# A change to a kernel

A Trainium2 kernel in Tile. Each change is traced through the code before it is run; then its result is given, and at the end why.

## The inputs

From the reference program:

~~~python
D_MODEL = 1024
BATCH = 1
SEQ = 2048
DEPTH = 1
D_MIX = 2 * D_MODEL
D_ATT = D_MIX // 2
ATT_HEAD_DIM = 64
ATT_HEADS = D_ATT // ATT_HEAD_DIM
ATT_STEPS = 128
DILATIONS = (1, 4, 16)
D_SSM = D_MIX - D_ATT
SSM_HEAD_DIM = 64
SSM_HEADS = D_SSM // SSM_HEAD_DIM
SSM_GROUPS = 2
SSM_STATE = 128
CONV_WIDTH = 4
CHUNK = 128
D_CONV = D_SSM + 2 * SSM_GROUPS * SSM_STATE
D_IN_PROJ = 4 * D_ATT + D_SSM + D_CONV + SSM_HEADS
SPLITS = (D_ATT, 2 * D_ATT, 3 * D_ATT, 4 * D_ATT, 4 * D_ATT + D_SSM, 4 * D_ATT + D_SSM + D_CONV)
NORM_EPS = 1e-5
kernel_name = 'hybrid_dilated_attn_ssd_block'
_drawn_inputs = setup_inputs
def setup_inputs(seed: int = 0) -> dict:
    key = jax.random.key(seed)
    ks = jax.random.split(key, 14)
    beta = (8.0 * DEPTH) ** -0.25
    f32 = jnp.float32
    x = jax.random.normal(ks[0], (BATCH, SEQ, D_MODEL), f32)
    col_scale = np.ones((D_IN_PROJ,), np.float32)
    col_scale[2 * D_ATT:3 * D_ATT] = beta
    col_scale[4 * D_ATT + D_SSM:4 * D_ATT + 2 * D_SSM] = beta
    w_in = jax.random.normal(ks[1], (DEPTH, D_MODEL, D_IN_PROJ), f32) * (D_MODEL ** -0.5) * jnp.asarray(col_scale)
    conv_w = jax.random.normal(ks[2], (DEPTH, CONV_WIDTH, D_CONV), f32) * (CONV_WIDTH ** -0.5)
    conv_b = 0.02 * jax.random.normal(ks[3], (DEPTH, D_CONV), f32)
    dt0 = jnp.exp(jax.random.uniform(ks[4], (DEPTH, SSM_HEADS), f32, math.log(1e-3), math.log(1e-1)))
    dt_bias = dt0 + jnp.log(-jnp.expm1(-dt0))
    a_log = jnp.log(jax.random.uniform(ks[5], (DEPTH, SSM_HEADS), f32, 1.0, 16.0))
    d_skip = 1.0 + 0.1 * jax.random.normal(ks[6], (DEPTH, SSM_HEADS), f32)
    att_norm_g = 1.0 + 0.1 * jax.random.normal(ks[7], (DEPTH, D_ATT), f32)
    ssm_norm_g = 1.0 + 0.1 * jax.random.normal(ks[8], (DEPTH, D_SSM), f32)
    w_out = jax.random.normal(ks[9], (DEPTH, D_MIX, D_MODEL), f32) * (D_MIX ** -0.5) * beta
    ln_g = 1.0 + 0.1 * jax.random.normal(ks[10], (DEPTH, D_MODEL), f32)
    ln_b = 0.02 * jax.random.normal(ks[11], (DEPTH, D_MODEL), f32)
    return {'x': x, 'w_in': w_in, 'conv_w': conv_w, 'conv_b': conv_b, 'dt_bias': dt_bias,
            'a_log': a_log, 'd_skip': d_skip, 'att_norm_g': att_norm_g, 'ssm_norm_g': ssm_norm_g,
            'w_out': w_out, 'ln_g': ln_g, 'ln_b': ln_b}
def setup_inputs(seed=0):
    import zlib
    import numpy as np
    out = dict(_drawn_inputs(seed))
    spreads = {}
    factors = {'conv_b': 3.806, 'ln_b': 2.849, 'd_skip': 2.683}
    for name, (base, spread) in spreads.items():
        noise = np.random.default_rng([zlib.crc32(name.encode()), seed]).standard_normal(out[name].shape)
        drawn = base * np.exp(spread * noise) if base else spread * noise
        out[name] = __import__('jax').numpy.asarray(drawn.astype(out[name].dtype))
    for name, factor in factors.items():
        out[name] = (out[name] * factor).astype(out[name].dtype)
    return out
~~~

## The kernel

This version passes the check below. Parts that the changes do not touch are left out, as marked.

~~~python
from contextlib import ExitStack
import numpy as np
import concourse.bass as bass
import concourse.tile as tile
from concourse import mybir
from concourse._compat import with_exitstack
F32 = mybir.dt.float32
F32R = mybir.dt.float32r
AF = mybir.ActivationFunctionType
OP = mybir.AluOpType
PSUM = bass.MemoryType.PSUM
DRAM = bass.MemoryType.DRAM
S = 2048
D = 1024
NR = 16
NJ = 128
BIG = 1.0e30
EPS = 1e-5
RR = [4 * (r % 4) + r // 4 for r in range(NR)]
OPTS = dict(schedule_with_timeline_sim=True)
ALPHA = float(np.float32(2.0 ** 0.25))
@with_exitstack
def hybrid_layer(ctx, tc, xT, xc, w52, wv, convw, convb, dtb, alog, dskp, gcol, wout,
                 lng, lnb, tabs, cst, out):
    nc = tc.nc
    def dap(t, off, ap):
        return bass.AP(tensor=t.tensor, offset=t.offset + off, ap=ap)
    ORDER = [*range(8, 16), *range(8)]
    consts = ctx.enter_context(tc.tile_pool(name="consts", bufs=1))
    dram = ctx.enter_context(tc.tile_pool(name="scr", bufs=1, space=DRAM))
    def dtile(name, shape):
        return dram.tile(shape, F32, name=name, tag=name)
# ... lines 33 to 53 left out
    ident = consts.tile([128, 128], F32, name="ident")
    one = consts.tile([128, 1], F32, name="one")
    nc.gpsimd.memset(one, 1.0)
    epst = consts.tile([128, 1], F32, name="epst")
    nc.gpsimd.memset(epst, EPS)
    gc = consts.tile([128, 16], F32, name="gc")
    def evac(i, o, a):
        if i % 2:
            nc.vector.tensor_copy(o, a)
        else:
            nc.scalar.copy(o, a)
    LEFT = ("B11", "T1", "B21", "T2", "B22", "T4", "T3")
    with ExitStack() as c1:
        sm = c1.enter_context(tc.tile_pool(name="sm", bufs=1))
        pp = c1.enter_context(tc.tile_pool(name="pp", bufs=5, space=PSUM))
        ss = c1.enter_context(tc.tile_pool(name="ss", bufs=3, space=PSUM))
        tri = sm.tile([128, 128], F32, name="tri")
        cw = sm.tile([128, 12, 4], F32, name="cw")
        cb = sm.tile([128, 12], F32, name="cb")
        dsk = sm.tile([128, 8], F32, name="dsk")
        def sums_load(pool, p, k):
            r = [pool.tile([128, 1024], F32, name="st", bufs=4 if p == 0 else 2) for _ in range(2)]
            for h in range(2):
                kk = k + 4 * h
                nc.sync.dma_start(r[h], xT[kk * 128:(kk + 1) * 128, p * 1024:(p + 1) * 1024])
            return r
        def sums_part(pool, p, k, r, c):
            b11, b12, b21, b22 = r[0][:, 0:512], r[0][:, 512:1024], r[1][:, 0:512], r[1][:, 512:1024]
            nm, o, a, b = (("T1", b11, b12, b11), ("T3", b12, b22, b12), ("T2", b22, b22, b11),
                           ("T4", b21, b22, b21))[c]
            nc.vector.tensor_tensor(o, a, b, op=OP.subtract)
            t = pool.tile([128, 2, 512], F32R, name="to", bufs=6 if p == 0 else 2)
            nc.scalar.copy(t[:, 0], o)
            nc.vector.tensor_tensor(t[:, 1], o, t[:, 0].bitcast(F32), op=OP.subtract)
            nc.sync.dma_start(dap(d_T[p, nm], k * 512, [[2048, 128], [128 * 2048, 2], [1, 512]]), t.bitcast(F32))
        def split_w(e, hf, raw, t, store=True):
            g = gc[:, e:e + 1]
            nc.scalar.activation(t[:, 0], raw, AF.Copy, scale=g)
            nc.vector.scalar_tensor_tensor(t[:, 1], raw, g, t[:, 0].bitcast(F32), op0=OP.mult, op1=OP.subtract)
            put_w = lambda queue: queue.dma_start(d_wo[e][:, :, hf * 512:hf * 512 + 512], t.bitcast(F32))
            if store:
                put_w(nc.sync)
            else:
                after(2, lambda: put_w(nc.gpsimd))
        with tc.tile_pool(name="ts", bufs=1, reuse_waits="tile") as ts, \
                tc.tile_pool(name="xp", bufs=1, reuse_waits="tile") as xp, \
                tc.tile_pool(name="vp", bufs=1, side="right", reuse_waits="tile") as vp:
            xh, xl = [[None, None] for k in range(8)], [[None, None] for k in range(8)]
            for i in range(2):
                for k in range(8):
                    xh[k][i] = xp.tile([128, 1024], F32R, name=f"xh{k}_{i}")
                    xl[k][i] = xp.tile([128, 1024], F32R, name=f"xl{k}_{i}")
            vw = {}
            COLS = ((0, 256), (256, 256), (512, 256), (768, 272))
            def load_v(pc, k):
                c0, w = COLS[pc]
                vh, vl = [vp.tile([128, 272], F32R, name=f"v{p}{k}")[:, 0:w] for p in "hl"]
                raw = vp.tile([128, 272], F32, name="vraw", bufs=5)[:, 0:w]
                nc.sync.dma_start(raw, wv[:, k, c0:c0 + w])
                nc.scalar.copy(vh, raw)
                nc.gpsimd.tensor_tensor(vl, raw, vh.bitcast(F32), op=OP.subtract)
                vw[k] = (vh, vl)
            def v_mm(ps, pc, r, k):
                s = slice(r % 8 * NJ, r % 8 * NJ + NJ)
                h, l = xh[k][r // 8][:, s], xl[k][r // 8][:, s]
                ps = ps[:, 0:COLS[pc][1]]
                nc.tensor.matmul(ps, h, vw[k][0], start=(k == 0), stop=False)
                nc.tensor.matmul(ps, h, vw[k][1], start=False, stop=False)
                nc.tensor.matmul(ps, l, vw[k][0], start=False, stop=(k == 7))
            vts = {}
            dtj = vp.tile([128, 256], F32, name="dtj")
            def v_out(ps, pc, r):
                c0, w = COLS[pc][0], 256
                if pc == 3:
                    nc.vector.tensor_copy(dtj[:, 16 * r:16 * r + 16], ps[:, w:w + 16])
                r4, s4 = r // 4, r % 4
                if s4 == 0:
                    vts[0] = vp.tile([128, 4, 256], F32, name="vt", bufs=2)
                vt = vts[0]
                evac(r, vt[:, s4, :], ps[:, 0:w])
                if s4 == 3:
                    nc.sync.dma_start(dap(d_v[0], r4 * 4 * 128 * D + c0, [[D, 128], [128 * D, 4], [1, w]]), vt)
            def load_x(k, i):
                st = ts.tile([128, 1024], F32, name="st", bufs=4)
                for s in [slice(0, 512), slice(512, 1024)] if k == i == 0 else [slice(0, 1024)]:
                    nc.sync.dma_start(st[:, s], xT[k * 128:(k + 1) * 128, i * 1024:(i + 1) * 1024][:, s])
                    nc.scalar.copy(xh[k][i][:, s], st[:, s])
                    nc.vector.tensor_tensor(xl[k][i][:, s], st[:, s], xh[k][i].bitcast(F32)[:, s],
                                            op=OP.subtract)
            def quarters(p):
                for k in range(4):
                    for nm, kk, s in (("B11", k, 0), ("B21", k + 4, 0), ("B22", k + 4, 512)):
                        for a, x in enumerate((xh, xl)):
                            nc.sync.dma_start(d_T[p, nm][a][:, k], x[kk][p].bitcast(F32)[:, s:s + 512])
            for pc in range(4):
                for i in range(2):
                    pst = [pp.tile([128, 512], F32, name="pp") for _ in range(5)]
                    pst += [ss.tile([128, 512], F32, name="ss") for _ in range(3)]
# ... lines 152 to 174 left out
                if pc > 1:
                    for e in range(4 * pc - 8, 4 * pc - 4):
                        raw = ts.tile([128, 1024], F32, name="st", bufs=4)
                        nc.sync.dma_start(raw, wout[e * 128:(e + 1) * 128])
                        for hf in range(2):
                            split_w(e, hf, raw[:, 512 * hf:512 * hf + 512],
                                    ts.tile([128, 2, 512], F32R, name="to", bufs=6))
            nc.sync.dma_start(d_dt.rearrange("j r h -> j (r h)"), dtj)
        wp = c1.enter_context(tc.tile_pool(name="wp", bufs=7, reuse_waits="tile"))
        wr = c1.enter_context(tc.tile_pool(name="wr", bufs=7, reuse_waits="tile"))
        tp = c1.enter_context(tc.tile_pool(name="tp", bufs=1, reuse_waits="tile"))
        ev = c1.enter_context(tc.tile_pool(name="ev", bufs=6, reuse_waits="tile"))
        def token_side(p):
            T = []
            def step(nm):
                def f():
                    T.append([tp.tile([128, 4, 512], F32R, name=f"T{nm}{x}") for x in "hl"])
                    for a, t in enumerate(T[-1]):
                        nc.gpsimd.dma_start(t.rearrange("p k t -> p (k t)"),
                                            d_T[p, nm][a].rearrange("p k t -> p (k t)"))
                return f
            return T, [step(nm) for nm in LEFT]
        def column_load(ct0, ct1, queue=nc.gpsimd, part=False):
            q = {}
            def load(nm, ct, h):
                q[nm] = wr.tile([128, 4, 128], F32, name="wr")
                queue.dma_start(q[nm], w52[ct][:, 4 * h:4 * h + 4, :])
            def first():
                q["S1"] = wr.tile([128, 4, 128], F32, name="wr")
                load("A11", ct0, 0)
            if part:
                return q, [lambda: load("A11", ct0, 0), lambda: load("A12", ct0, 1), lambda: load("A22", ct1, 1)]
            return q, [first, lambda: load("A12", ct0, 1), lambda: load("A22", ct1, 1), lambda: load("A21", ct1, 0)]
        SUMS = (1, 3, 4, 6)
        def column_side(q, save=None):
            W = []
            tt = lambda o, a, b, op=OP.subtract: nc.vector.tensor_tensor(q[o], q[a], q[b], op=op)
            def slot():
                W.append(wp.tile([128, 2, 4, 128], F32R, name="w"))
            def two(i, nm):
                t = W[i]
                nc.scalar.copy(t[:, 0], q[nm])
                nc.gpsimd.tensor_tensor(t[:, 1], q[nm], t[:, 0].bitcast(F32), op=OP.subtract)
                if save is not None and i in SUMS:
                    nc.sync.dma_start(d_wc[save, i], t.bitcast(F32).rearrange("p a k c -> p (a k c)"))
            def sums():
                tt("S1", "A21", "A22", OP.add)
                tt("A21", "A11", "A21")
# ... lines 223 to 227 left out
        def column_reload(u, q):
            W = []
            def step(i):
                t = wp.tile([128, 2, 4, 128], F32R, name="w")
                if i in SUMS:
                    nc.gpsimd.dma_start(t.rearrange("p a k c -> p (a k c)"), d_wc[u, i])
                else:
                    nm = {0: "A11", 2: "A12", 5: "A22"}[i]
                    nc.scalar.copy(t[:, 0], q[nm])
                    nc.gpsimd.tensor_tensor(t[:, 1], q[nm], t[:, 0].bitcast(F32), op=OP.subtract)
                W.append(t)
            return W, [lambda: None] + [lambda i=i: step(i) for i in range(7)]
        later, count = {}, [0]
        def after(n, f):
            later.setdefault(count[0] + n, []).append(f)
        def flush():
            while later.get(count[0]):
                later[count[0]].pop(0)()
            count[0] += 1
        def products(W, T, fin, to=None):
            def mm(ps, i, start=True):
                w, (th, tl) = W[i], T[i]
                for k in range(4):
                    nc.tensor.matmul(ps, w[:, 0, k], th[:, k], start=start and k == 0, stop=False,
                                     skip_group_check=not start)
                    nc.tensor.matmul(ps, w[:, 0, k], tl[:, k], start=False, stop=False,
                                     skip_group_check=not start)
                    nc.tensor.matmul(ps, w[:, 1, k], th[:, k], start=False, stop=(k == 3),
                                     skip_group_check=not start)
            def keep(ps):
                e = ev.tile([128, 512], F32, name="ev")
                nc.scalar.copy(e, ps)
                return e
            def put(ci, q, a, e, op=OP.add):
                if to:
                    v = lambda x: x.rearrange("p (s j) -> p s j", j=NJ)
                    nc.vector.tensor_tensor(to(ci, q), v(a), v(e), op=op)
                else:
                    nc.vector.tensor_tensor(e, a, e, op=op)
                after(1, lambda: fin(ci, q, e))
            pa, pd, pc, pb = [pp.tile([128, 512], F32, name="pp") for _ in range(4)]
# ... lines 269 to 290 left out
        def fin_z(p, i):
            def f(ci, q, e):
                nc.scalar.activation(e, e, AF.Silu)
                s = 512 * (2 * p + q)
                nc.sync.dma_start(d_za[i + ci][:, s:s + 512], e)
            return f
        def fin_qk(p, i, scale):
            dh, dl = (d_kh, d_kl) if scale == 1.0 else (d_qh, d_ql)
            def f(ci, q, e):
                hi = ev.tile([128, 512], F32R, name="ev")
                nc.scalar.activation(hi, e, AF.Copy, scale=scale)
                nc.vector.scalar_tensor_tensor(e, e, scale, hi.bitcast(F32), op0=OP.mult, op1=OP.subtract)
                s = slice(512 * (2 * p + q), 512 * (2 * p + q) + 512)
                nc.sync.dma_start(dh[i + ci][:, s], hi.bitcast(F32))
                nc.sync.dma_start(dl[i + ci][:, s], e)
            return f
        def fin_zs(p, i):
            t = cp.tile([128, 16, 2, 8, 8], F32, name="ez", bufs=1)
            def f(ci, q, e):
                nc.scalar.activation(t[:, :, ci, 4 * q:4 * q + 4].rearrange("p n r j -> p r n j"),
                                     e.rearrange("p (r n j) -> p r n j", r=4, j=8), AF.Silu)
                if (ci, q) == (1, 0):
                    nc.sync.dma_start(dap(d_zs[i // 4], 256 * p + i % 4 * 64,
                                          [[512, 128], [128 * 512, 16], [1, 128]]),
                                      t.rearrange("p n c r j -> p n (c r j)"))
            return f
        def fin_u(i):
            def f(ci, q, e):
                nc.sync.dma_start(d_cu[i + ci][:, q], e)
            return f
        def conv_tile(i, U):
            u = cp.tile([128, 19, NJ], F32, name="U", bufs=2)
            for tb in range(2):
                nc.gpsimd.dma_start(u[:, 3 + tb:19:4, :], d_cu[i][:, tb].rearrange("p (s j) -> p s j", j=NJ))
            nc.gpsimd.dma_start(u[:, 0, 1:NJ], d_cu[i][:, 1, 3 * NJ:4 * NJ - 1])
            nc.gpsimd.memset(u[:, 0:3, 0:1], 0.0)
            U.append(u)
        def conv_fin(i, U):
            def f(ci, q, e):
                nc.vector.tensor_copy(U[ci][:, 1 + q, 1:NJ], U[ci][:, 17 + q, 0:NJ - 1])
                if (ci, q) in ((1, 0), (0, 1)):
                    for n, g in enumerate(conv_steps(U[ci], i + ci)):
                        after((0, 1, 2, 3, 5)[n] + 4 * ci, g)
            return f
        def conv_steps(U, i):
            acc = []
            def first():
                acc.append(cp.tile([128, NR, NJ], F32, name="acc", bufs=1))
                nc.scalar.activation(acc[0], U[:, 0:16, :], AF.Copy, scale=cw[:, i, 0:1])
            def tap(j):
                return lambda: nc.vector.scalar_tensor_tensor(acc[0], U[:, j:j + 16, :], cw[:, i, j:j + 1], acc[0],
                                                              op0=OP.mult, op1=OP.add)
# ... lines 343 to 356 left out
        dts = sm.tile([128, 16, 16], F32, name="dts")
        cs = sm.tile([128, 16, 16], F32, name="cs")
        een = sm.tile([128, 16, 16], F32, name="een")
        dec = sm.tile([128, 16, 16], F32, name="dec")
        def decays(dp):
            ones = dp.tile([128, 128], F32, name="ones")
            nc.gpsimd.memset(ones, 1.0)
            dtbt = dp.tile([128, 16], F32, name="dtbt")
            nc.sync.dma_start(dtbt, dtb)
            al = dp.tile([128, 16], F32, name="al")
            nc.sync.dma_start(al, alog)
            bb = lambda a: a[:, None, :].to_broadcast([128, 16, 16])
            v3 = lambda a: a.rearrange("p (n h) -> p n h", h=16)
            xr = dp.tile([128, 16, 16], F32, name="xr")
            for r in range(NR):
                nc.sync.dma_start(xr[8 * r:8 * r + 8], dap(d_dt, r * 16, [[256, 8], [2048, 16], [1, 16]]))
            yield
            nc.vector.tensor_tensor(xr, xr, bb(dtbt), op=OP.add)
            u = dp.tile([128, 16, 16], F32, name="u")
            nc.scalar.activation(u, xr, AF.Abs)
            nc.scalar.activation(u, u, AF.Exp, scale=-1.0)
            z = dp.tile([128, 16, 16], F32, name="z")
            nc.vector.tensor_scalar(z, u, 2.0, None, op0=OP.add)
            nc.vector.reciprocal(z, z)
            nc.vector.tensor_tensor(z, z, u, op=OP.mult)
            z2 = dp.tile([128, 16, 16], F32, name="z2")
            nc.vector.tensor_tensor(z2, z, z, op=OP.mult)
            h = dp.tile([128, 16, 16], F32, name="h")
            nc.vector.tensor_scalar(h, z2, 2.0 / 17, 2.0 / 15, op0=OP.mult, op1=OP.add)
            for m in (13, 11, 9, 7, 5, 3, 1):
                nc.vector.tensor_tensor(h, h, z2, op=OP.mult)
                nc.vector.tensor_scalar(h, h, 2.0 / m, None, op0=OP.add)
            nc.vector.tensor_tensor(h, h, z, op=OP.mult)
            nc.vector.tensor_scalar(xr, xr, 0.0, None, op0=OP.max)
            nc.vector.tensor_tensor(dts, xr, h, op=OP.add)
            nc.scalar.activation(al, al, AF.Exp)
            nc.vector.tensor_scalar(al, al, -1.0, None, op0=OP.mult)
            adt = dp.tile([128, 16, 16], F32, name="adt")
            nc.vector.tensor_tensor(adt, dts, bb(al), op=OP.mult)
            yield
            pc = ss.tile([128, 512], F32, name="ss")
            a2 = adt.rearrange("p n h -> p (n h)")
            nc.tensor.matmul(pc[:, 0:256], tri, a2, start=True, stop=True)
            nc.tensor.matmul(pc[:, 256:512], ones, a2, start=True, stop=True)
            nc.vector.tensor_copy(cs, v3(pc[:, 0:256]))
            nc.vector.tensor_tensor(een, v3(pc[:, 256:512]), cs, op=OP.subtract)
            nc.scalar.activation(een, een, AF.Exp)
            nc.scalar.activation(dec, v3(pc[:, 256:512]), AF.Exp)
            yield
            pt2 = ss.tile([128, 512], F32, name="ss")
            for i in range(2):
                nc.tensor.transpose(pt2[:, i * 128:(i + 1) * 128],
                                    cs.rearrange("p n h -> p (n h)")[:, i * 128:(i + 1) * 128], ident)
            cst2 = dp.tile([128, 2, 128], F32, name="cst2")
            nc.vector.tensor_copy(cst2, pt2[:, 0:256].rearrange("p (i l) -> p i l", l=128))
            nc.sync.dma_start(dap(d_cs, 0, [[128, 128], [128 * 128, 2], [1, 128]]), cst2)
        def copy_v(d, b):
            o = (b % 4 * 512 + b // 4 * 32, 8 * b)[d - 1]
            nc.gpsimd.dma_start(d_v[d][b], dap(d_v[0], o * D, [[128 * D, (4, 16)[d - 1]], [D, (32, 8)[d - 1]], [1, D]]))
        b64 = lambda a, n, g: a[:, n, 8 * g:8 * g + 8][:, :, None].to_broadcast([128, 8, 64])
        h64 = lambda a: a.rearrange("p (h e) -> p h e", e=64)
        v4 = lambda a: a.rearrange("p (c l) -> p c l", l=128)
        def ssd_load(n, g):
            A = dict(n=n, g=g)
            A["csb"] = csb = sd.tile([128, 8, 128], F32, name="csb", bufs=1)
            A["xs"] = xs = sd.tile([128, 4, 128], F32, name="xs", bufs=2)
            nc.scalar.dma_start(xs, d_xs[g][n])
            A["bc"] = bc = sd.tile([128, 2, 128], F32, name="bc", bufs=2)
            nc.scalar.dma_start(bc, d_bc[g][:, n])
            nc.scalar.dma_start(csb, dap(d_cs, (n * 16 + g * 8) * 128, [[0, 128], [128, 8], [1, 128]]))
            return A
        def ssd1(A):
            n, g, xs, bc, csb = [A[k] for k in ("n", "g", "xs", "bc", "csb")]
            px = ss.tile([128, 512], F32, name="ss")
            for c in range(4):
                nc.tensor.transpose(px[:, c * 128:(c + 1) * 128], xs[:, c, :], ident)
            A["xdt"] = xdt = sd.tile([128, 512], F32, name="xdt")
            nc.vector.tensor_tensor(h64(xdt), h64(px), b64(dts, n, g), op=OP.mult)
            A["pb"] = pb = ss.tile([128, 512], F32, name="ss")
            nc.tensor.transpose(pb[:, 0:128], bc[:, 0, :], ident)
            nc.tensor.matmul(pb[:, 128:256], bc[:, 0, :], bc[:, 1, :], start=True, stop=True)
            if n < 15:
                A["bs"] = bs = [sd.tile([128, 128], F32R, name=f"bs{p}", bufs=2) for p in "hl"]
                nc.scalar.copy(bs[0], pb[:, 0:128])
                A["xde"] = xde = sd.tile([128, 512], F32, name="xde")
                nc.gpsimd.tensor_tensor(h64(xde), h64(xdt), b64(een, n, g), op=OP.mult)
            A["mt"] = mt = sd.tile([128, 8, 128], F32, name="mt")
            for h in range(8):
                nc.scalar.activation(mt[:, h, :], csb[:, h, :], AF.Relu, scale=-1.0,
                                     bias=cs[:, n, 8 * g + h:8 * g + h + 1])
        def ssd2(A):
            n, g, csb, mt, pb = [A[k] for k in ("n", "g", "csb", "mt", "pb")]
            nc.scalar.activation(mt, mt, AF.Exp, scale=-1.0)
            nc.vector.tensor_tensor(pb[:, 256:384], pb[:, 128:256], tri, op=OP.mult)
            if n < 15:
                nc.vector.tensor_tensor(A["bs"][1], pb[:, 0:128], A["bs"][0].bitcast(F32), op=OP.subtract)
            nc.vector.tensor_tensor(mt, mt, pb[:, 256:384][:, None, :].to_broadcast([128, 8, 128]), op=OP.mult)
            if n < 15:
                A["xds"] = xds = [sd.tile([128, 512], F32R, name=f"xde{p}") for p in "hl"]
                nc.scalar.copy(xds[0], A["xde"])
                nc.gpsimd.tensor_tensor(xds[1], A["xde"], xds[0].bitcast(F32), op=OP.subtract)
            if n:
                A["e2"] = e2 = sd.tile([128, 4, 128], F32, name="e2")
                ce = csb.rearrange("p (q a) l -> p q a l", a=2)
                for a in range(2):
                    nc.scalar.activation(e2[64 * a:64 * a + 64], ce[64 * a:64 * a + 64, :, a, :], AF.Exp)
        def ssd3(A):
            g = A["g"]
            A["xd"] = xd = sd.tile([128, 4, 128], F32, name="xd")
            A["zt"] = zt = sd.tile([128, 2, 4, 64], F32, name="zt", bufs=1)
            nc.scalar.dma_start(zt, d_zs[g][A["n"]])
        def ssd4(A):
            n, g, xdt, mt, xd = [A[k] for k in ("n", "g", "xdt", "mt", "xd")]
            if n:
                po = ss.tile([128, 512], F32, name="ss")
                for c in range(4):
                    nc.tensor.matmul(po[:, c * 128:(c + 1) * 128], H[g][:, c * 128:(c + 1) * 128],
                                     A["bc"][:, 1, :], start=True, stop=True)
                y = sd.tile([128, 4, 128], F32, name="y")
                nc.vector.tensor_tensor(y, v4(po), A["e2"], op=OP.mult)
                if n < 15:
                    nc.gpsimd.tensor_tensor(h64(H[g]), h64(H[g]), b64(dec, n, g), op=OP.mult)
            pd = ss.tile([128, 512], F32, name="ss")
            for h in range(8):
                a = h % 2
                nc.tensor.matmul(pd[64 * a:64 * a + 64, (h // 2) * 128:(h // 2) * 128 + 128],
                                 xdt[:, h * 64:h * 64 + 64], mt[:, h, :], start=True, stop=True)
            for c in range(4):
                nc.vector.scalar_tensor_tensor(xd[:, c], A["xs"][:, c], dsk[:, 4 * g + c:4 * g + c + 1],
                                               pd[:, 128 * c:128 * c + 128], op0=OP.mult, op1=OP.add)
            if n:
                nc.gpsimd.tensor_tensor(xd, xd, y, op=OP.add)
        def ssd5(A):
            n, g, xd, zt = [A[k] for k in ("n", "g", "xd", "zt")]
            if n < 15:
                bs, xds = A["bs"], A["xds"]
                pst = ss.tile([128, 512], F32, name="ss")
                for i, (a, b) in enumerate(((0, 0), (0, 1), (1, 0))):
                    nc.tensor.matmul(pst, bs[a], xds[b], start=(i == 0), stop=(i == 2))
                if n:
                    nc.vector.tensor_tensor(H[g], H[g], pst, op=OP.add)
                else:
                    nc.vector.tensor_copy(H[g], pst)
            yz = xd.rearrange("p c (h l) -> p c h l", h=2)
            nc.vector.tensor_tensor(yz, yz, zt.rearrange("p h c l -> p c h l"), op=OP.mult)
            nc.sync.dma_start(d_us[g][n], xd)
        def ssd6(A):
            n, g, xd = A["n"], A["g"], A["xd"]
            if n < 4:
                yh, yl = [sd.tile([128, 512], F32R, name=f"xde{p}") for p in "hl"]
                y1 = xd.rearrange("p c l -> p (c l)")
                nc.scalar.copy(yh, y1)
                nc.vector.tensor_tensor(yl, y1, yh.bitcast(F32), op=OP.subtract)
                for p, t in enumerate((yh, yl)):
                    nc.sync.dma_start(d_uh[g][n][:, p], v4(t.bitcast(F32)))
        conv, zs = [("c", i) for i in range(0, 12, 2)], [("s", i) for i in range(0, 8, 2)]
        rest = []
        for i in range(0, 8, 2):
            rest += [("q", i), ("k", i), ("z", i)]
        one_ = [x for i in range(4) for x in (conv[i], zs[i])]
        jobs = [(0, x) for x in one_ + conv[4:]]
        jobs += [(1, x) for x in one_ + [conv[4], rest[0], conv[5]] + rest[1:]]
        jobs += [(2, x) for x in rest]
        base = {"c": 40, "s": 32, "q": 0, "k": 8, "z": 24}
        cts = [(base[k] + i, base[k] + i + 1) for _, (k, i) in jobs]
        T, steps = token_side(0)
        q, steps_ = column_load(*cts[0])
        for f in steps_:
            f()
        W, prep = column_side(q)
        for f in prep[:4]:
            f()
        for f in steps:
            f()
        for f in prep[4:]:
            f()
        q, steps_ = column_load(*cts[1])
        for f in steps_:
            f()
        units = [(n, g) for n in range(16) for g in range(2)]
        spots = [7 * 23 + 63 * i // 13 if i < 13 else 7 * 32 + 4 * (i - 13) for i in range(32)]
        SSD, sd, H, q2, U2, Un = {}, None, None, None, None, None
        def ssd_plan():
            nonlocal sd, H
            cps.close()
            sd = c1.enter_context(tc.tile_pool(name="sd", bufs=1, side="right", reuse_waits="tile"))
            H = [sd.tile([128, 512], F32, name=f"H{g}") for g in range(2)]
            def load(i):
                SSD[i] = ssd_load(*units[i])
            for i, at in enumerate(spots):
                n0 = at - count[0]
                after(n0 - 3, lambda i=i: load(i))
                for d, f in ((0, ssd1), (1, ssd2), (2, ssd3), (3, ssd4), (4, ssd5), (5, ssd6)):
                    after(n0 + d, lambda i=i, f=f: f(SSD[i]))
        cps = ExitStack()
        cp = cps.enter_context(tc.tile_pool(name="cpa", bufs=1, side="right", reuse_waits="tile"))
        E = mybir.EngineType
        with tc.manual_schedule(engines={E.PE, E.DVE, E.Activation, E.Pool}):
            sub = ExitStack()
            dps = decays(sub.enter_context(tc.tile_pool(name="dtp", bufs=1, side="right", reuse_waits="tile")))
            next(dps)
            def wout_load(j):
                raw = sums.tile([128, 512], F32, name="woraw", bufs=3)
                nc.scalar.dma_start(raw, wout[j // 2 * 128:j // 2 * 128 + 128, j % 2 * 512:j % 2 * 512 + 512])
                after(3, lambda: split_w(j // 2, j % 2, raw, sums.tile([128, 2, 512], F32R, name="wot", bufs=4), False))
            for j in range(16):
                later.setdefault(7 * 5 + 1 + 5 * j // 3, []).append(lambda j=j: wout_load(16 + j))
            for j in range(32):
                later.setdefault(4 * j + 3, []).append(lambda j=j: copy_v(1 + j // 16, j % 16))
            sums = sub.enter_context(tc.tile_pool(name="sums", bufs=1, side="right", reuse_waits="tile"))
            raws = {0: sums_load(sums, 1, 0)}
            for m, (ph, (kind, i)) in enumerate(jobs):
                p = ph % 2
                nT = T
                if m + 1 < len(jobs):
                    ph2 = jobs[m + 1][0]
                    if ph2 == 2 and ph2 == ph:
                        nW, prep = column_reload(m + 1 - 32, q)
                    else:
                        u = rest.index(jobs[m + 1][1]) if ph2 == 1 and jobs[m + 1][1] in rest[1:] else None
                        nW, prep = column_side(q, u)
                    for j, f in enumerate(prep):
                        after(j, f)
                    if ph2 != ph:
                        nT, steps = token_side(ph2 % 2)
                        for j in range(7):
                            after(j, steps[j])
                if m + 2 < len(jobs):
                    q2, steps_ = column_load(*cts[m + 2], nc.scalar, m + 2 > 32)
                    for n, f in zip((3, 4, 6, 7), steps_):
                        after(n, f)
                if 10 < m + 1 < len(jobs) and jobs[m + 1][1][0] == "c":
                    Un = [None]
                    after(6, lambda i=jobs[m + 1][1][1], U=Un: (U.clear(), conv_tile(i, U)))
                to = None
                if kind == "c" and p == 0:
                    fin = fin_u(i)
                elif kind == "c":
                    U, U2 = U2 or [], None
                    if not U:
                        after(0, lambda i=i, U=U: conv_tile(i, U))
                    after(4, lambda i=i, U=U: conv_tile(i + 1, U))
                    to = lambda ci, q, U=U: U[ci][:, 5 + q:19:4, :]
                    fin = conv_fin(i, U)
                elif kind == "s":
                    fin = fin_zs(p, i)
                elif kind == "z":
                    fin = fin_z(p, i)
                else:
                    fin = fin_qk(p, i, -0.125 if kind == "q" else 1.0)
                if m == 22:
                    after(3, ssd_plan)
                if 1 <= m < 5:
                    for c in range(4):
                        after(1 + c, lambda c=c, k=m - 1: sums_part(sums, 1, k, raws[k], c))
                    if m < 4:
                        after(5, lambda k=m: raws.__setitem__(k, sums_load(sums, 1, k)))
                U2, Un = Un, None
                products(W, T, fin, to)
                W, T, q = nW, nT, q2
                if m in (1, 2, 3):
                    next(dps, None)
                if m == 4:
                    sub.close()
                    sums = sub.enter_context(tc.tile_pool(name="wo", bufs=1, side="right", reuse_waits="tile"))
                if m == 9:
                    sub.close()
                    cps.close()
                    cp = cps.enter_context(tc.tile_pool(name="cpb", bufs=1, side="right", reuse_waits="tile"))
            while any(later.values()):
                flush()
    with ExitStack() as c2:
        qk = [c2.enter_context(tc.tile_pool(name="qk0", bufs=1, side="right", reuse_waits="tile"))]
        qq = c2.enter_context(tc.tile_pool(name="qq", bufs=1, side="right", reuse_waits="tile"))
        qk.append(c2.enter_context(tc.tile_pool(name="qk1", bufs=1, side="right", reuse_waits="tile")))
        stp = c2.enter_context(tc.tile_pool(name="stp", bufs=2, side="right", reuse_waits="tile"))
        cm_ = c2.enter_context(tc.tile_pool(name="cm", bufs=1, side="right", reuse_waits="tile"))
        psN = c2.enter_context(tc.tile_pool(name="psN", bufs=2, space=PSUM, reuse_waits="tile"))
        io = c2.enter_context(tc.tile_pool(name="io", bufs=1, reuse_waits="tile"))
        psS = c2.enter_context(tc.tile_pool(name="psS", bufs=4, space=PSUM, reuse_waits="tile"))
        psT = c2.enter_context(tc.tile_pool(name="psT", bufs=2, space=PSUM, reuse_waits="tile"))
        f2 = lambda a: a.rearrange("p r j -> p (r j)")
        f4 = lambda a: a.rearrange("p a b j -> p (a b j)")
        def load_pair(pr):
            A = {"pr": pr, "num": [], "tab": {}, "v": {}, "q": {0: []}, "k": []}
            A["st"] = stp.tile([128, 192], F32, name="st")
            return A
        def load_qk(A):
            pr = A["pr"]
            for x, src, to in (("qh", d_qh, A["q"][0]), ("kh", d_kh, A["k"]),
                               ("ql", d_ql, A["q"][0]), ("kl", d_kl, A["k"])):
                t = (qq if x[0] == "q" else qk[pr % 2]).tile([128, NR, NJ], F32R, name=x, bufs=1)
                nc.gpsimd.dma_start(f2(t), src[pr])
                to.append(t)
        def load_dil(A, d):
            pr = A["pr"]
            tb = A["tab"][d] = io.tile([128, 2, (128, 256, 256)[d]], F32, name=f"tb{d}", bufs=1)
            c0 = (512, 256, 0)[d]
            nc.sync.dma_start(tb, tabs[2 * pr:2 * pr + 2, :, c0:c0 + tb.shape[2]].rearrange("h p c -> p h c"))
            v = A["v"][d] = io.tile([128, 16, 128], F32, name="v", bufs=3)
            nc.gpsimd.dma_start(v, d_v[d][:, :, pr * 128:pr * 128 + 128].rearrange("b p e -> p b e"))
        def stat(A, k, d, h, blk):
            kh = 2 * k + h
            if d == 0:
                c = kh * 16 + blk
            elif d == 1:
                c = 64 + blk // 4 * 16 + kh * 4 + blk % 4
            else:
                c = 128 + kh * 16 + blk
            return A["st"][:, c:c + 1]
        def permute(A, d):
            A["q"][d] = []
            for src in A["q"][0]:
                t, qi = io.tile([128, 16, 128], F32R, name="qp", bufs=4), src.bitcast(F32)
                for i in range(4):
                    if d == 1:
                        nc.gpsimd.tensor_copy(
                            t.rearrange("p (n b) (s j) -> p b s n j", b=4, s=4)[:, i],
                            qi.rearrange("p (b s) (n j) -> p b s n j", b=4, n=4)[:, i])
                    else:
                        nc.gpsimd.tensor_copy(
                            t.rearrange("p n (r j) -> p n r j", j=8)[:, 4 * i:4 * i + 4],
                            qi.rearrange("p r (n j) -> p n r j", j=8)[:, 4 * i:4 * i + 4])
                A["q"][d].append(t)
        def first(d, qd, b):
            return d == 0 or qd == 0 and (d == 1 or b == 0)
        def scores(A, d, qd, half):
            P = io.tile([128, 2, 2, 256], F32, name="P", bufs=3)
            tab = A["tab"][d]
            sp = [psS.tile([128, 512], F32, name="S") for h in range(2)]
            for b in range(2):
                bq = 2 * half + b
                blk = 4 * qd + bq
                w = 128 if first(d, qd, bq) else 256
                if d == 0:
                    kv = lambda t: t[:, blk, :]
                    ov = lambda a: a
                elif d == 1:
                    kv = lambda t: t[:, 4 * bq:4 * bq + 4, 32 * qd + 32 - w // 4:32 * qd + 32].rearrange(
                        "p s (h j) -> p s h j", j=32)
                    ov = lambda a: a.rearrange("p (h s j) -> p s h j", s=4, j=32)
                else:
                    kv = lambda t: t[:, :, 8 * blk + 8 - w // 16:8 * blk + 8].rearrange(
                        "p r (h j) -> p r h j", j=8)
                    ov = lambda a: a.rearrange("p (h r j) -> p r h j", r=16, j=8)
                for m, (x, y) in enumerate(((0, 0), (0, 1), (1, 0))):
                    for h in range(2):
                        hr = slice(64 * h, 64 * h + 64)
                        nc.tensor.matmul(ov(sp[h][:, 256 * b:256 * b + w]), A["q"][d][x][hr, blk],
                                         kv(A["k"][y][hr]), start=(m == 0), stop=(m == 2))
            for h in range(2):
                for b in range(2):
                    blk = 4 * qd + 2 * half + b
                    f = first(d, qd, 2 * half + b)
                    w = 128 if f else 256
                    c0 = 256 * b
                    nc.vector.tensor_tensor_reduce(P[:, h, b, 256 - w:256], sp[h][:, c0:c0 + w],
                                                   tab[:, h, tab.shape[2] - w:], 1.0, 3.0e38,
                                                   OP.add, OP.min, accum_out=stat(A, 0, d, h, blk))
            for h in range(2):
                for b in range(2):
                    blk = 4 * qd + 2 * half + b
                    w = 128 if first(d, qd, 2 * half + b) else 256
                    p = P[:, h, b, 256 - w:256]
                    nc.scalar.activation(p, p, AF.Exp, bias=stat(A, 0, d, h, blk), scale=-1.0,
                                         accum_out=stat(A, 1, d, h, blk))
            return P
        def transposes(d, qd, half, P):
            pts = {}
            for which in (0, 1):
                bl = [b for b in range(2) if which or not first(d, qd, 2 * half + b)]
                if not bl:
                    continue
                tp = psT.tile([128, 2, 2, 128], F32, name="T")
                for h in range(2):
                    for b in bl:
                        nc.tensor.transpose(tp[:, h, b], P[:, h, b, 128 * which:128 * which + 128], ident)
                pt = io.tile([128, 2, 2, 128], F32, name="PT", bufs=4)
                nc.vector.tensor_copy(pt[:, :, bl[0]:2], tp[:, :, bl[0]:2])
                pts[which] = pt
            return pts
        def values(A, d, qd, half, pts):
            if half == 0:
                if qd == 0:
                    A["num"].append(cm_.tile([128, NR, NJ], F32, name="num", bufs=6))
                A["N"] = psN.tile([128, 512], F32, name="N")
            nm, num, v = A["N"], A["num"][d], A["v"][d]
            for b in range(2):
                bq = 2 * half + b
                blk = 4 * qd + bq
                f = first(d, qd, bq)
                kb = blk - 4 if d == 1 else blk - 1
                for k, which in ((blk, 1),) if f else ((kb, 0), (blk, 1)):
                    for h in range(2):
                        nc.tensor.matmul(nm[64 * h:64 * h + 64, bq * 128:bq * 128 + 128],
                                         v[:, k, 64 * h:64 * h + 64], pts[which][:, h, b],
                                         start=(f or not which), stop=bool(which))
            if half == 1:
                if d == 0:
                    nc.scalar.copy(f2(num[:, 4 * qd:4 * qd + 4, :]), nm)
                elif d == 1:
                    nc.scalar.copy(num.rearrange("p (b s) j -> p b s j", b=4)[:, :, :, 32 * qd:32 * qd + 32],
                                   nm.rearrange("p (b s j) -> p b s j", b=4, s=4))
                else:
                    nc.scalar.copy(num.rearrange("p r (n j) -> p n r j", j=8)[:, 4 * qd:4 * qd + 4],
                                   nm.rearrange("p (b r j) -> p b r j", b=4, r=16))
        def statistics(A, part):
            pr, st, dst = A["pr"], A["st"], d_st[A["pr"]]
            w = (128, 64)[part]
            ps = psN.tile([128, 512], F32, name="N")
            nc.tensor.transpose(ps[0:w, 0:128], st[:, 128 * part:128 * part + w], ident)
            t = cm_.tile([128, 128], F32, name="sT", bufs=1)
# ... lines 769 to 778 left out
        def gather(A):
            cm = A["cm"] = cm_.tile([128, 3, 2, 32], F32, name="cm")
            nc.sync.dma_start(cm, dap(d_st[A["pr"]], 0, [[32, 128], [2 * S, 6], [1, 32]]))
        def weights(A, part):
            m_, s_ = A["cm"][:, :, 0], A["cm"][:, :, 1]
            if part == 0:
                mm = A["mm"] = cm_.tile([128, 32], F32, name="mm")
# ... lines 786 to 797 left out
        def combine(A, d):
# ... lines 799 to 804 left out
            if d < 3:
                wb = cm_.tile([128, NR, NJ], F32, name="wb", bufs=3)
# ... lines 807 to 810 left out
                if d == 2 and last:
                    for i in range(4):
                        u7.append(io.tile([128, 2, 2, 128], F32, name="PT", bufs=4).rearrange("p a b t -> p (a b) t"))
# ... lines 814 to 821 left out
            zt = cm_.tile([128, NR, NJ], F32, name="wb", bufs=3)
            nc.sync.dma_start(f2(zt), d_za[pr])
            u = f2(cm_.tile([128, NR, NJ], F32, name="wb", bufs=3))
# ... lines 825 to 830 left out
        def big(name, dt=F32R):
            pool, n = ring[name]
            return f2(pool.tile([128, NR, NJ], dt, name=name.split("_")[0], bufs=n))
        def load_w(e, name):
            t = big(name)
            nc.gpsimd.dma_start(t, d_wo[e].rearrange("p a c -> p (a c)"))
            W[e] = t[:, 0:D], t[:, D:2 * D]
        def row():
            return f4(io.tile([128, 2, 2, 256], F32, name="P", bufs=3))
        def part(t, a):
            return t[:, a * D:a * D + D].rearrange("p (c t) -> p c t", t=128)
        def fetch_parts(n, br):
            t = SP[n, br] = free.pop(0) if len(free) else big(UT.pop(0))
            if br and n < 4:
                for g in range(2):
                    nc.gpsimd.dma_start(t.rearrange("p (a c t) -> p a c t", a=2, t=128)[:, :, 4 * g:4 * g + 4],
                                        d_uh[g][n])
        def fetch_raw(n, br):
            u = raw[n, br] = row().rearrange("p (c t) -> p c t", t=128)
            if br:
                for g in range(2):
                    (nc.gpsimd if n < 2 else nc.sync).dma_start(u[:, 4 * g:4 * g + 4], d_us[g][n])
            else:
                nc.sync.dma_start(u[:, 0:7], d_ua[n])
        def split(n, br, cs=slice(0, 8)):
            if br and n < 4:
                return
            u, t = raw[n, br], SP[n, br]
            if not br and cs.stop == 8:
                nc.vector.tensor_copy(u[:, 7, :], u7[n // 4][:, n % 4])
            nc.scalar.copy(part(t, 0)[:, cs], u[:, cs])
            nc.vector.tensor_tensor(part(t, 1)[:, cs], u[:, cs], part(t, 0)[:, cs].bitcast(F32), op=OP.subtract)
        def squares(n, br):
            u = raw.pop((n, br))
            nc.scalar.activation(u, u, AF.Square)
            sr[n, br] = f2(io.tile([128, 2, 256], F32, name="tb1", bufs=1))[:, 0:128]
            nc.vector.tensor_reduce(sr[n, br], u.rearrange("p c t -> p t c"), axis=mybir.AxisListType.X, op=OP.add)
        def residual(n):
            o = O[n] = os_[n // 2][:, n % 2 * D:n % 2 * D + D] if n < 4 else O.pop(n - 4)
            (nc.gpsimd if n < 2 else nc.sync).dma_start(o, xc[n * 128:(n + 1) * 128, :])
            nc.scalar.activation(o, o, AF.Copy, scale=ALPHA)
        raw, sr = {}, {}
        UT = ["num", "num", "qp"]
        banks = [("S", psS), ("S", psS), ("S", psS), ("S", psS), ("T", psT), ("T", psT)]
        def product(n, br):
# ... lines 876 to 878 left out
            for hf in range(2):
                s = slice(hf * 512, hf * 512 + 512)
                name, pool = banks[0]
                banks.append(banks.pop(0))
                ps = pool.tile([128, 512], F32, name=name)
                for e in range(8):
# ... lines 885 to 887 left out
                    nc.tensor.matmul(ps, ul[:, e, :], wh, start=False, stop=(e == 7))
                pss.append(ps)
                if hf == 0:
                    pn = psN.tile([128, 512], F32, name="N")
                    nc.tensor.matmul(pn[:, 0:1], sr.pop((n, br)), one, start=True, stop=True)
            free.append(t)
            return pss, pn
        def add(n, br, pss, pn):
            r = small[:, 8 * n + br:8 * n + br + 1]
            nc.scalar.activation(r, pn[:, 0:1], AF.Sqrt, bias=epst, scale=1.0 / D)
            nc.vector.reciprocal(r, r)
            o = O[n]
            for hf in range(2):
                s = slice(hf * 512, hf * 512 + 512)
                nc.vector.scalar_tensor_tensor(o[:, s], pss[hf], r, o[:, s], op0=OP.mult, op1=OP.add)
# ... lines 903 to 924 left out
        def gate(d, eng):
            num = f2(pairs[7]["num"][d])
            eng.tensor_tensor(num, num, zt7, op=OP.mult)
        O = {}
# ... lines 929 to 931 left out
        TA = 2
        E = mybir.EngineType
        with tc.manual_schedule(engines={E.PE, E.DVE, E.Activation, E.Pool}):
# ... lines 935 to 989 left out
            A = pairs[7]
            small = stp.tile([128, 192], F32, name="st")
# ... lines 992 to 1041 left out
    def fill(lo, hi, qpos, kpos, dil):
        steps = qpos[:, None] - kpos[None, :]
        ok = (steps >= 0) & (steps <= 128)
        dist = (steps * dil).astype(np.float32)
        for h in range(16):
            t[h, :, lo:hi] = np.where(ok, slopes[h] * dist, np.float32(BIG))
# ... lines 1048 to 1054 left out
def _consts():
    c = np.zeros((128, 256), np.float32)
    p = np.arange(128)
    tl = 16 * (p % 8) + np.array(RR)[p // 8]
    c[:, 0:128] = np.eye(128)
    c[:, 128:256] = tl[:, None] <= tl[None, :]
    return c
def _arrays(x, w_in, conv_w, conv_b, dt_bias, a_log, d_skip, att_norm_g, ssm_norm_g, w_out, ln_g, ln_b):
    A = {}
# ... lines 1064 to 1081 left out
def kernel(**inputs):
# ... lines 1083 to 1086 left out
    args = [nc.dram_tensor(n, a.shape, mybir.dt.from_np(a.dtype), kind="ExternalInput").ap()
            for n, a in arrays.items()]
    args.append(nc.dram_tensor("out_0_dram", (S, D), F32, kind="ExternalOutput").ap())
# ... lines 1090 to 1095 left out
~~~

## The check

Each version is built for the chip and then run in the instruction-level simulator with its race detector on. The run must end, and the outputs must be finite and agree with the reference within bounds. A version can fail by a data race, a semaphore race, a deadlock, NaN or inf, wrong values, a read of memory that it has not written, or a refusal by the build. The simulator fills memory that was never written with NaN and refuses most reads of bytes that still belong to an earlier tile. Tile gives a tile its slot at its first write; tiles of one tag take their slots in the order in which the code first writes them, while other ready work may be reordered; a deadlock over slots is found when the kernel is built. The race detector takes semaphore waits and drains, with what follows from them, as order. Queue order serves between TensorE's matmuls and transposes, except in the row-tile case below; on another engine it does not order a compute instruction's write after an earlier compute instruction's read, whatever the distance. It also counts as data races, when nothing orders them, two engines on one PSUM bank and 32-partition quadrant, reads included; two matmuls from different row tiles of one tiling mode into one bank and quadrant; and two Pool instructions in which different Q7 cores both read or both write the same 16 partitions, the cores being counted from each operand's start partition. A wait on an engine's compute instruction covers its earlier compute instructions. Most reads of SBUF or PSUM bytes last written under another tensor's name are refused, padding included.

## Change 1, to the kernel above

~~~diff
--- before.py
+++ after.py
@@ -560,9 +560,9 @@
                 nc.scalar.dma_start(raw, wout[j // 2 * 128:j // 2 * 128 + 128, j % 2 * 512:j % 2 * 512 + 512])
                 after(3, lambda: split_w(j // 2, j % 2, raw, sums.tile([128, 2, 512], F32R, name="wot", bufs=4), False))
             for j in range(16):
-                later.setdefault(7 * 5 + 1 + 5 * j // 3, []).append(lambda j=j: wout_load(16 + j))
+                later.setdefault(35 + 4 * j // 3, []).append(lambda j=j: wout_load(16 + j))
             for j in range(32):
-                later.setdefault(4 * j + 3, []).append(lambda j=j: copy_v(1 + j // 16, j % 16))
+                later.setdefault(4 * j + (3 if j < 13 else 25), []).append(lambda j=j: copy_v(1 + j // 16, j % 16))
             sums = sub.enter_context(tc.tile_pool(name="sums", bufs=1, side="right", reuse_waits="tile"))
             raws = {0: sums_load(sums, 1, 0)}
             for m, (ph, (kind, i)) in enumerate(jobs):
~~~

### Trace

1. The diff, hunk by hunk. The `wout_load` line changes its tick from `7 * 5 + 1 + 5 * j // 3` to `35 + 4 * j // 3`. It touches the tags `woraw` (bufs=3) and `wot` (bufs=4) of the pool held in `sums`, the scalar and gpsimd DMA queues, and `d_wo[8..15]`. The `copy_v` line leaves j < 13 at `4 * j + 3` and moves j = 13..31 to `4 * j + 25`. It touches only `d_v[0]`, `d_v[1]`, `d_v[2]` in DRAM and the gpsimd queue.

2. The ticks. `4 * j // 3` is (4j)//3, so the loads fall at 35, 36, 37, 39, 40, 41, 43, 44, 45, 47, 48, 49, 51, 52, 53, 55. The old ticks began 36, 37, 39, 41 and ended at 61. Each split is registered by `after(3, ...)`, so splits run at 38, 39, 40, 42, ..., 58. The stores, through `after(2, lambda: put_w(nc.gpsimd))`, run at 40, 41, 42, 44, ..., 60.

3. Can the load at tick 35 enter the pool that is about to close? `sub.close()` and the new `wo` pool follow `products` of m == 4. The body that calls `flush` is left out. `W` and `T` have seven entries each (`LEFT`), and `spots` starts at 7 * 23 with `ssd_plan` set in job 22, which agrees with seven ticks a job. No printed flush precedes the loop. Job 4 therefore spends ticks 28..34, and tick 35 is the first of job 5, after `sums` names the `wo` pool. The old `+ 1` was one tick of slack beyond that border. `sums` is looked up at call time, so both the raw tile and the tile made at tick 38 come from `wo`.

4. Does anything still use the old `sums` and `dtp` bytes at tick 35? The last `sums_part` calls come at 28 + 1..4 = 29..32. The decays generator ends with `next` after job 3. Their stores sit on `nc.sync` and may still be in flight. The new pool is made with `reuse_waits="tile"`, so the first write of `woraw` waits for those tiles' accessors, all emitted earlier. The load being one tick sooner changes how long it waits, not whether it waits.

5. Do three `woraw` slots suffice? Within a tick the load is first in the list, being registered before the loop, and a split follows. At 35, 36, 37 the slots fill with j = 0, 1, 2. At 39, j = 3 takes the slot of j = 0, split at 38. At 40, j = 4 takes that of j = 1, split at 39. In the middle, j = 8 at 45 takes that of j = 5 (load 41, split 44). At the end, j = 15 at 55 takes that of j = 12 (load 51, split 54). Every release is emitted at least one tick before the load needing it, though with no spare tick left.

6. Could `wot` block? Tile j = 4 is first written at 43 and takes the slot of j = 0, whose store was emitted at 40. Tile j = 5 at 44 follows the store at 41. The last, j = 15 at 58, takes that of j = 11 (load 49, store 54). The scalar-queue load waits on ScalarE and VectorE readers emitted earlier; those wait on earlier loads and on gpsimd stores emitted earlier. No edge points forward in the manual order, so these slots form no cycle.

7. Does all this end before the second `sub.close()`? That comes after job 9, at tick 70; the last store is at 60, formerly 66. The lambdas in `wout_load` capture that call's own `j` and `raw`, and the loop binds `j=j`. All sixteen halves, e = 8..15, are still written. `d_wo` is read by `load_w` later, under Tile's tracked dependency.

8. The copies. j = 12 stays at 51; j = 13 goes to 77, j = 22 to 113, j = 31 to 149. There are 10 + 22 + 12 = 44 jobs, so ticks reach 307, and the `while any(later.values())` loop also drains leftovers. No copy is dropped. `lambda j=j` keeps d and b, so all 32 blocks are written with the same offsets.

9. Does a reader or writer move across these copies? `d_v[0]` is written only in the projection phase by `v_out`, before the loop. `d_v[1]` and `d_v[2]` are read by `load_dil`, in the section opened after the loop. Although the Trainium skill says two DMAs on one queue are unordered, Tile places completion waits for DRAM tiles. The delayed copies hold no SBUF slot, so sharing the Pool queue with `conv_tile` loads from job 10 on can delay those but cannot close a cycle.

10. Weighing. Shapes, operands, engines and pool sizes are untouched. The riskiest new access is the `woraw` write at tick 35, closed by the `wo` pool opened after job 4 and its `reuse_waits="tile"`; next is the tight three-slot rotation, closed by splits one tick ahead. The remaining doubt is the omitted flush placement. The forecast is a pass.

Verdict before the run: it passes the check (chance of passing: 90 in 100).

### Result

The version passed the check. It also gave the right result on a Trainium2 chip.

## Why change 1 passed

A near version deadlocked:

~~~text
DeadlockException: Deadlock detected!
Tile woraw_3472 (needed by I-3473, InstDMACopy from kernel.py::560) is waiting for a slot of tag 'woraw' (without tag= or offset=, a tile's tag is its name) of pool 'wo' (bufs=3); all of that tag's slots are held by woraw_3405, woraw_3429, woraw_3450.
If the tiles on a line above must be live at the same time, raise bufs= for their tag or give some of them another tag.
  line 1090, in kernel: with tile.TileContext(nc, **OPTS) as tc:
~~~

From that version to this one:

~~~diff
--- before.py
+++ after.py
@@ -561,5 +561,5 @@
                 after(3, lambda: split_w(j // 2, j % 2, raw, sums.tile([128, 2, 512], F32R, name="wot", bufs=4), False))
             for j in range(16):
-                later.setdefault(35 + 13 * j // 10, []).append(lambda j=j: wout_load(16 + j))
+                later.setdefault(35 + 4 * j // 3, []).append(lambda j=j: wout_load(16 + j))
             for j in range(32):
                 later.setdefault(4 * j + (3 if j < 13 else 25), []).append(lambda j=j: copy_v(1 + j // 16, j % 16))
~~~

The place nearest to breaking is the three-slot `woraw` rotation. `wout_load` first writes its raw tile by a DMA on `nc.scalar`, and `after(3, ...)` puts `split_w`, which reads that tile, three ticks later. ScalarE is under `manual_schedule`, so the load stands in the same queue as the `nc.scalar.activation` that must run before a slot is freed. Loads were registered before the loop; in a shared tick the load is popped before the split.

So load j must come later than tick(j-3) + 3. With `35 + 4 * j // 3` the gap is always 4: j = 3 at 39 follows the split of j = 0 at 38, and j = 15 at 55 follows the split of j = 12 at 54.

The near version's `35 + 13 * j // 10` gives 35, 36, 37, 38. Load j = 3 shares tick 38 with the split of j = 0 and is emitted first. It waits for a slot whose release stands behind it. The message fits: `woraw_3472` waits in pool `wo` while three `woraw` tiles hold all slots. That `woraw_3472` is j = 3 is likely; the message gives no j. The rule comes from the code's order and the message. The build stopped there; nothing reached a chip. This version also ran correctly on trn2.

The trace in hindsight. The forecast was right. Step 5 decided it: it put the load ahead of the split inside a tick, then counted each release one tick before the load that needs it, 38 before 39 and 54 before 55. That is the margin the near version lost. Step 3's placement of tick 35 in job 5 rested on the left-out body of `products`, inferred from seven entries and from `7 * 23`. The near message names pool `wo` for `woraw`, which agrees with step 3 for the blocked tile. The pass leaves step 9's delayed `copy_v` calls without a fault in the check.

To carry over. When loads are packed closer in a manual order, check for each load that the last reader of the tile `bufs` allocations earlier is emitted before it, and settle ties in one tick by the order of registration.
